# A change to a kernel

A Trainium2 kernel in raw Bass. Each change is traced through the code before it is run; then its result is given, and at the end why.

## The inputs

From the reference program:

~~~python
D_MODEL = 1024
BATCH = 1
SEQ = 512
DEPTH = 1
CHUNK = 64
HEAD_DIM = 64
D_MIX = D_MODEL
LRU_WIDTH = D_MIX // 2
LRU_BLOCKS = LRU_WIDTH // HEAD_DIM
LRU_BLOCK_DIM = LRU_WIDTH // LRU_BLOCKS
CONV_WIDTH = 4
LRU_C = 8.0
SWA_HEADS = D_MIX // 4 // HEAD_DIM
SWA_KV_HEADS = max(SWA_HEADS // 2, 1)
SWA_GROUP = SWA_HEADS // SWA_KV_HEADS
SWA_WIDTH = SWA_HEADS * HEAD_DIM
WINDOW = 128
SWA_NW = WINDOW // CHUNK
SB_HEADS = D_MIX // 4 // HEAD_DIM
SB_WIDTH = SB_HEADS * HEAD_DIM
SB_BLOCK = 128
SPLIT_SIZES = (LRU_WIDTH, LRU_WIDTH, SWA_WIDTH, SWA_KV_HEADS * HEAD_DIM, SWA_KV_HEADS * HEAD_DIM, SB_WIDTH, SB_WIDTH, SB_WIDTH)
PROJ_WIDTH = sum(SPLIT_SIZES)
NUM_BUCKETS = 32
MAX_DISTANCE = 128
N_EXPERTS = 32
TOP_K = 4
D_EXPERT = D_MODEL
SWIGLU_ALPHA = 1.702
SWIGLU_LIMIT = 7.0
MOE_BLOCK = 256
DN_ALPHA = (2 * DEPTH) ** 0.25
DN_BETA = (8 * DEPTH) ** -0.25
LN_EPS = 1e-5
RMS_EPS = 1e-6
kernel_name = 'hybrid_lru_swa_stickbreak_moe_deepnorm'
def setup_inputs(seed: int = 0) -> dict:
    key = jax.random.key(seed)
    k = jax.random.split(key, 32)
    L, D = DEPTH, D_MODEL
    def nrm(i, shape, scale):
        return scale * jax.random.normal(k[i], shape, jnp.float32)
    u = jax.random.uniform(k[31], (L, LRU_WIDTH), jnp.float32, 0.9, 0.999)
    a0 = u ** (1.0 / LRU_C)
    lru_lambda = jnp.log(a0) - jnp.log1p(-a0)
    return {
        'x': nrm(0, (BATCH, SEQ, D), 1.0),
        'ln_in_g': 1.0 + nrm(1, (D,), 0.02),
        'ln_in_b': nrm(2, (D,), 0.02),
        'rel_bias': nrm(3, (NUM_BUCKETS, SWA_HEADS), 0.5),
        'w_in': nrm(4, (L, D, PROJ_WIDTH), D ** -0.5),
        'b_in': nrm(5, (L, PROJ_WIDTH), 0.01),
        'conv_w': nrm(6, (L, CONV_WIDTH, LRU_WIDTH), CONV_WIDTH ** -0.5),
        'conv_b': nrm(7, (L, LRU_WIDTH), 0.01),
        'w_rg_a': nrm(8, (L, LRU_BLOCKS, LRU_BLOCK_DIM, LRU_BLOCK_DIM), LRU_BLOCK_DIM ** -0.5),
        'b_rg_a': nrm(9, (L, LRU_WIDTH), 0.01),
        'w_rg_x': nrm(10, (L, LRU_BLOCKS, LRU_BLOCK_DIM, LRU_BLOCK_DIM), LRU_BLOCK_DIM ** -0.5),
        'b_rg_x': nrm(11, (L, LRU_WIDTH), 0.01),
        'lru_lambda': lru_lambda,
        'sinks': nrm(12, (L, SWA_HEADS), 0.5),
        'grp_gain': 1.0 + nrm(13, (L, D_MIX), 0.02),
        'w_out': nrm(14, (L, D_MIX, D), DN_BETA * D_MIX ** -0.5),
        'b_out': nrm(15, (L, D), 0.01),
        'ln1_g': 1.0 + nrm(16, (L, D), 0.02),
        'ln1_b': nrm(17, (L, D), 0.02),
        'w_router': nrm(18, (L, D, N_EXPERTS), D ** -0.5),
        'b_router': nrm(19, (L, N_EXPERTS), 0.01),
        'w_exp_in': nrm(20, (L, N_EXPERTS, D, 2 * D_EXPERT), D ** -0.5),
        'b_exp_in': nrm(21, (L, N_EXPERTS, 2 * D_EXPERT), 0.01),
        'w_exp_out': nrm(22, (L, N_EXPERTS, D_EXPERT, D), DN_BETA * D_EXPERT ** -0.5),
        'b_exp_out': nrm(23, (L, N_EXPERTS, D), 0.01),
        'ln2_g': 1.0 + nrm(24, (L, D), 0.02),
        'ln2_b': nrm(25, (L, D), 0.02),
    }
def setup_inputs(seed=0):
    import zlib
    import numpy as np
    out = dict(_drawn_inputs(seed))
    spreads = {}
    factors = {'b_rg_a': 24.066,
     'b_rg_x': 8.0,
     'sinks': 7.746,
     'grp_gain': 3.163,
     'b_out': 3.976,
     'b_router': 3.049,
     'b_exp_in': 8.0,
     'b_exp_out': 8.0,
     'ln2_g': 8.094,
     'ln2_b': 7.99}
    for name, (base, spread) in spreads.items():
        noise = np.random.default_rng([zlib.crc32(name.encode()), seed]).standard_normal(out[name].shape)
        drawn = base * np.exp(spread * noise) if base else spread * noise
        out[name] = jnp.asarray(drawn.astype(out[name].dtype))
    for name, factor in factors.items():
        out[name] = (out[name] * factor).astype(out[name].dtype)
    return out
~~~

## The kernel

This version passes the check below. Parts that the changes do not touch are left out, as marked.

~~~python
import math
from contextlib import ExitStack
import concourse.bass as bass
import numpy as np
from concourse import mybir
F32 = mybir.dt.float32
F32R = mybir.dt.float32r
BF16 = mybir.dt.bfloat16
I32 = mybir.dt.int32
ALU = mybir.AluOpType
ACT = mybir.ActivationFunctionType
AX = mybir.AxisListType
P = 128
SEQ = 512
D = 1024
NT = SEQ // P
KD = D // P
LRU_TILES = 4
CHUNK = 64
# ... lines 20 to 22 left out
E = 32
TOPK = 4
F = 1024
SLOTS = 128
# ... lines 27 to 29 left out
SW_LIMIT = 7.0
NEG = -1e30
MORE_PER_EXPERT = SEQ // SLOTS - 1
def most_over():
    best = 0
    for k in range(1, MORE_PER_EXPERT + 1):
        n = min(E, SEQ * TOPK // (SLOTS * k + 1))
        left = min(SEQ * TOPK - n * (SLOTS * k + 1), SEQ) if n < E else 0
# ... lines 38 to 40 left out
RAW = 12
PARTS = 4
CW = 2048
# ... lines 44 to 49 left out
PICKED = 9
SLOTS_AT = 9
BEHIND = 3
FIRST = BEHIND
# ... lines 54 to 64 left out
C_EIOTA = C_REL + NREL
C_TOK = C_EIOTA + E
C_DUMP = C_TOK + NT * PICKED
C_NEG_DUMP = C_DUMP + 1
C_EPS = C_NEG_DUMP + 1
NCONST = C_EPS + 1
# ... lines 71 to 75 left out
V_LAM = V_BX + 4
V_GAIN = V_LAM + 4
# ... lines 78 to 84 stand in the diff
def t5_buckets():
    rel = np.arange(NREL) - (P - 1)
# ... lines 87 to 114 left out
GROUPS = [(512, (0, 1, 2, 3)), (256, (4, 5)), (256, (6, 7))]
NORM_ORDER = [0, 1, 2]
IN_ORDER_K = [k for g in NORM_ORDER for k in GROUPS[g][1]]
# ... lines 118 to 137 left out
def hybrid_layer(nc, t, out):
    ctx = ExitStack()
    with ctx:
        def sem(name):
            return ctx.enter_context(nc.semaphore(name))
        def sb(name, shape, dt=F32, where=ctx):
            return where.enter_context(nc.sbuf_tensor(name, shape, dt))
# ... lines 145 to 147 left out
        acc_dram = dram("acc_dram", [SEQ + P, D])
        rel_dram = dram("rel_dram", [4, CHUNK, NREL])
        bias_dram = dram("bias_dram", [E, 4, 3, 512], BF16)
        psum = ctx.enter_context(nc.psum_tensor("banks", [P, 8, 512], F32))
        cst = sb("cst", [P, NCONST])
        vec = sb("vec", [P, NVEC])
        raw = sb("raw", [P, RAW, CW])
# ... lines 155 to 157 left out
        count = sb("count", [P, E])
        extra = sb("extra", [P, E])
        e_one = sb("e_one", [P, E])
        reach = sb("reach", [P, E])
        ov_int = sb("ov_int", [P, OVER + 1], I32)
        limit = sb("limit", [P, 1])
# ... lines 164 to 195 stand in the diff
        tmp = mb("tmp", [P, SEQ])
        stats = mb("stats", [P, NT, 2, 6])
        mv = mb("mv", [P, NT, 2])
        rstd = mb("rstd", [P, NT])
# ... lines 200 to 211 left out
        w_rt = mb("w_rt", [P, KD, E])
        b_rt = mb("b_rt", [1, E])
        left = mb("left", [P, NT, E])
        hot_b = mb("hot_b", [P, NT, E], BF16)
        strict_b = mb("strict_b", [P, P], BF16)
        ones_b = mb("ones_b", [P, P], BF16)
        cand = mb("cand", [P, NT, E])
        top = mb("top", [P, NT, 8])
        above = mb("above", [P, NT, E])
        level = mb("level", [P, NT, E])
# ... lines 222 to 229 stand in the diff
        prob = affine[:, :, :].rearrange("p a (b c) -> p (a b) c", c=P)
        spare = raw[:, MIX_RAW + 2:RAW, :].rearrange("p s n -> p (s n)")
# ... lines 232 to 250 left out
        sel0 = tmp[:, :].rearrange("p (i s) -> p i s", i=NT)
        t_a, t_x = (raw[:, s, :].rearrange("p (c s) -> p c s", c=LRU_TILES) for s in (MIX_RAW, MIX_RAW + 1))
        rms = [kdup[:, 0, 0:SEQ], kdup[:, 1, 0:SEQ], tmp[:, :]]
        squares = [conv_in[:, c, 0:SEQ] for c in range(4)]
        squares += [vshift[:, 2 * c:2 * c + 2, :, :].rearrange("p a b c -> p (a b c)") for c in range(2)]
        squares += [sbk[:, c, :] for c in range(2)]
# ... lines 257 to 263 stand in the diff
        first_set = sem("first_set")
        param_in = sem("param_in")
# ... lines 266 to 281 left out
        av_ready, av_copied = sem("av_ready"), sem("av_copied")
# ... lines 283 to 287 left out
        out_ready, out_added = sem("out_ready"), sem("out_added")
        var1_ready, std1_ready, h1_ready = sem("var1_ready"), sem("std1_ready"), sem("h1_ready")
# ... lines 290 to 298 stand in the diff
        limit_set = sem("limit_set")
        hi_done, lo_done, chunk_used = sem("hi_done"), sem("lo_done"), sem("chunk_used")
        x0_half_ready, x0_half_hi, x0_half_lo = sem("x0_half_ready"), sem("x0_half_hi"), sem("x0_half_lo")
# ... lines 302 to 313 left out
        def ring_slot(c0):
            return (c0 + MIX_RAW) % RAW
# ... lines 316 to 320 left out
        with mix, nc.Block() as block:
            @block.sync
            def _(sp):
                for i in range(NT):
                    sp.dma_start(x[:, i, :], t["x"][P * i:P * i + P, :]).then_inc(x_in[i], 16)
                for g in range(MIX_CHUNKS):
# ... lines 327 to 331 left out
                    if g == MIX_RAW:
                        sp.dma_start(gain_b, wide(t["ln_in_g"])).then_inc(wide_in, 16)
                        sp.dma_start(shift_b, wide(t["ln_in_b"])).then_inc(wide_in, 16)
                        sp.dma_start(bout_b[:, :], wide(t["b_out"])).then_inc(wide_in, 16)
                        sp.dma_start(w_rt[:, :, :], t["w_router"].rearrange("(k p) e -> p k e", p=P)).then_inc(rt_in, 16)
                        sp.dma_start(b_rt[:, :], t["b_router"]).then_inc(rt_in, 16)
# ... lines 338 to 340 left out
                def ahead(s):
                    e, c = divmod((s - MIX_RAW) % RAW, IN_CHUNKS)
                    sp.dma_start(raw[:, s, :], t["w_exp_in"][e, P * c:P * c + P, :]).then_inc(raw_in[s], 16)
# ... lines 344 to 346 left out
                sp.wait_ge(yn_ready, KD)
# ... lines 348 to 350 left out
                for m in range(3):
                    sp.dma_start(bias_dram[:, :, m, :], bias_parts[E * m:E * m + E, :].rearrange("e (n c) -> e n c", n=4))\
                      .then_inc(table_out, 16)
                for i in range(NT):
                    if i == NT - 1:
                        sp.wait_ge(out_ready, 2 * NT)
                        for s in range(MIX_RAW):
                            ahead(s)
# ... lines 359 to 368 stand in the diff
                act.dma_start(vec[:, :], t["channel_params"]).then_inc(param_in, 16)
                act.dma_start(cst[:, :], t["constants"]).then_inc(cst_in, 16)
                act.wait_ge(first_set, 1)
                act.activation(first[:, :], first[:, :], ACT.Sqrt)
                for i in range(NT):
                    act.wait_ge(var_ready, i + 1)
                    act.activation(rstd[:, i:i + 1], rstd[:, i:i + 1], ACT.Sqrt).then_inc(std_ready, 1)
                act.wait_ge(param_in, 16)
                for k in range(KD):
                    act.wait_ge(hT_ready, k + 1)
                    act.activation(hT[:, k, :], psum[:, k, :], ACT.Identity, scale=vec[:, V_LNG + k:V_LNG + k + 1],
                                   bias=vec[:, V_LNB + k:V_LNB + k + 1]).then_inc(hT_copied, 1)
# ... lines 381 to 383 left out
                def job(name):
# ... lines 385 to 428 left out
                    elif kind == "v":
                        j = c // 2
                        for b in range(2):
                            r = slice(64 * b, 64 * b + 64)
                            src = bank[r, :].rearrange("p (c b q) -> p c b q", b=2, q=CHUNK)
                            at = 4 * CHUNK * (c % 2)
# ... lines 435 to 510 left out
                            act.activation(squares[c], y[:, c, :], ACT.Square).then_inc(y_sq, 1)
                act.wait_ge(bsrc_free, 1)
# ... lines 513 to 540 stand in the diff
                pool.memset(first[:, :], 1.0).then_inc(first_set, 1)
# ... lines 542 to 549 left out
                pool.wait_ge(hT_ready, KD)
# ... lines 551 to 587 left out
            def _(dve):
# ... lines 589 to 637 left out
                def group_norm(g):
# ... lines 639 to 641 left out
                    for c in GROUPS[g][1]:
                        dve.scalar_tensor_tensor(y[:, c, :], y[:, c, :], vec[:, V_GAIN + c:V_GAIN + c + 1],
# ... lines 644 to 649 stand in the diff
                        for b in range(NT):
                            blk = lg[:, KOFF[b]:KOFF[b] + P]
                            last = dve.tensor_tensor(blk, blk, strict, ALU.mult)
                        last.then_inc(sp_ready, 1)
                    elif what == "s":
# ... lines 655 to 657 left out
                        dve.tensor_tensor(z2, z2, psum[:, 5:7, 0:384], ALU.subtract).then_inc(sums_used, 1)
# ... lines 659 to 677 left out
                    elif what == "window":
# ... lines 679 to 700 left out
                        dve.tensor_tensor(prob[:, :, :], prob[:, :, :],
                                          psums[:, :].unsqueeze(2).broadcast_to([P, 16, P]), ALU.mult).then_inc(win_prob, 1)
# ... lines 703 to 723 left out
                        group_norm(n)
# ... lines 725 to 734 stand in the diff
                        dve.drain()
                        dve.bn_stats(stats[:, i, n, :], r)
                    dve.drain()
                    dve.bn_aggr(mv[:, i, :], stats[:, i, :, :])
                    dve.drain()
                    dve.tensor_scalar(rstd[:, i:i + 1], mv[:, i, 1:2], LN_EPS, None, ALU.add).then_inc(var1_ready, 1)
# ... lines 741 to 773 stand in the diff
                flat = "p i e -> p (i e)"
                dve.tensor_tensor_scan(cand[:, :, :].rearrange(flat), restart[:, :, :].rearrange(flat),
                                       level[:, :, :].rearrange(flat), 0.0, ALU.mult, ALU.add)
# ... lines 777 to 781 left out
                dve.tensor_tensor(hot_b[:, :, :], above[:, :, :], level[:, :, :], ALU.add).then_inc(hot_ready, 1)
# ... lines 783 to 793 left out
                def occupants(out, e):
                    iota = cst[:, C_IOTA:C_IOTA + SLOTS].unsqueeze(1).broadcast_to([P, NT, SLOTS])
# ... lines 796 to 801 stand in the diff
                    part = gate_parts[:, :, m, 0:E]
                    dve.tensor_copy(part, gate[:, :, :] if m == 0 else left[:, :, :])
                    dve.drain()
# ... lines 805 to 831 stand in the diff
                for i in range(NT):
                    pe.wait_ge(xn_ready, i + 1)
                    for k in range(KD):
# ... lines 835 to 838 left out
                def job(name):
# ... lines 840 to 858 left out
                    if name[0] == "q":
                        g = int(name[1])
                        tiles = GROUPS[g][1]
# ... lines 862 to 885 left out
                    if name[:2] in ("bv", "sv"):
                        tiles, lo, width, row = (range(2 * half, 2 * half + 2), 0, 256, 128) if name[0] == "b" else (
# ... lines 888 to 929 left out
                def project(i, h, ks):
                    b = sum_bank(i)
                    w = raw[:, 2 * h:2 * h + 2, :].rearrange("p s (k n) -> p s k n", k=KD)
                    for k in ks:
                        if i == 0 and h == 0:
                            pe.wait_ge(yn_ready, IN_ORDER_K.index(k) + 1)
                        if i == 0 and k == IN_ORDER_K[0]:
                            for s in (2 * h, 2 * h + 1):
                                pe.wait_ge(mix_in[s], MIX_FULL[s])
                        last = pe.matmul(psum[:, b + h, :], y[:, k, P * i:P * i + P], w[:, :, k, :], start=(k == IN_ORDER_K[0]),
                                         stop=(k == IN_ORDER_K[-1]))
                    if ks[-1:] == IN_ORDER_K[-1:]:
                        last.then_inc(out_ready, 1)
                for what, n in STEPS:
# ... lines 944 to 948 left out
                    elif what == "rel":
                        pe.wait_ge(rel_in, 16)
                        pe.wait_ge(hT_copied, KD)
# ... lines 952 to 955 left out
                    elif what == "s":
# ... lines 957 to 981 stand in the diff
                    for _ in range(n):
                        pe.matmul(psum[:, 0, 0:P], ident, ones, start=True, stop=True)
                project(0, 0, IN_ORDER_K[EARLY:normed_by(NORM_ORDER[0])])
                pe.wait_ge(job_copied, JOB[f"q{NORM_ORDER[-1]}"])
                project(0, 1, IN_ORDER_K[:normed_by(NORM_ORDER[0])])
                for g in NORM_ORDER[1:]:
# ... lines 988 to 1033 stand in the diff
        glu_lin = eb("glu_lin", [P, 2 * F])
        glu, lin = glu_lin[:, 0:F], glu_lin[:, F:2 * F]
        ye = eb("ye", [P, D])
        b_out = eb("b_out", [P, D])
        a_hi = eb("a_hi", [P, KD, SLOTS], F32R)
        a_lo = eb("a_lo", [P, KD, SLOTS], F32R)
# ... lines 1040 to 1047 stand in the diff
        rank_e = eb("rank_e", [P, NT])
        bias_in = eb("bias_in", [P, 512], BF16)
# ... lines 1050 to 1059 left out
        b_out_in, gateT_ready, gateT_copied = sem("b_out_in"), sem("gateT_ready"), sem("gateT_copied")
        hidden_ready, gated_ready, act_ready = sem("hidden_ready"), sem("gated_ready"), sem("act_ready")
# ... lines 1062 to 1068 stand in the diff
        s = raw[:, MIX_RAW:MIX_RAW + 2, :].rearrange("p a (b n) -> p (a b) n", n=D)
        gain2, shift2 = raw[:, MIX_RAW + 2, 0:D], raw[:, MIX_RAW + 2, D:2 * D]
# ... lines 1071 to 1089 left out
        with ex, nc.Block() as block:
            @block.sync
            def _(sp):
                def load(src, turn, c0):
# ... lines 1094 to 1097 left out
                    sp.wait_ge(lo_done, stream(turn, c0) - (RAW - 1))
# ... lines 1099 to 1251 left out
            def _(pool):
                def held():
                    pool.sem_inc(pool_steps, 1)
                def pick(v, e, base=None):
                    if not (isinstance(v, int) and v <= FIRST):
                        pool.wait_ge(slots_picked, v - FIRST)
# ... lines 1258 to 1269 left out
                def gather(v, col=0):
                    if not (isinstance(v, int) and v < FIRST):
                        pool.wait_ge(slots_ready, v + 1 - FIRST)
                    pool.wait_ge(xT_ready, v)
# ... lines 1274 to 1277 left out
                def scatter(v, col):
                    pool.wait_ge(y_scaled, v + 1)
                    if not is_first(v):
                        pool.wait_ge(scattered, 16 * v)
                    held()
# ... lines 1283 to 1289 stand in the diff
                pool.drain()
                pool.tensor_copy(tok[:, :, :], cst[:, C_TOK:C_TOK + NT * PICKED].rearrange("p (i c) -> p i c", i=NT))
# ... lines 1292 to 1297 stand in the diff
                gather(2)
                def step(i, pick_next=True, gather_next=True):
# ... lines 1300 to 1309 left out
                pool.wait_ge(over_known, 1)
                more = pool.value_load(ov_int[0:1, OVER:OVER + 1], min_val=0, max_val=OVER)
                with pool.If(more > 0):
# ... lines 1313 to 1315 left out
                    pool.wait_ge(over_ready, 1)
# ... lines 1317 to 1331 left out
            def _(dve):
                def part(turn, c0):
# ... lines 1334 to 1337 left out
                    dve.tensor_tensor(lo[:, c0 % PARTS, :], raw[:, ring_slot(c0), :], w_hi.bitcast(F32),
                                      ALU.subtract).then_inc(lo_done, 1)
                def slots(v):
                    dve.wait_ge(slots_picked, v + 1 - FIRST)
# ... lines 1342 to 1354 left out
                    dve.tensor_copy(dst_row[:, :], slot[:, :, 0]).then_inc(slots_ready, 1)
                def x_part(v):
                    dve.wait_ge(x_hi_done, v + 1)
                    dve.tensor_tensor(x_lo[:, :, :], psum[:, 6:8, :].rearrange("p a (b s) -> p (a b) s", s=SLOTS),
                                      x_hi[:, :, :].bitcast(F32), ALU.subtract).then_inc(x_lo_done, 1)
                def a_part(v):
                    dve.wait_ge(a_hi_done, v + 1)
                    dve.tensor_tensor(a_lo[:, :, :], psum[:, 6:8, :].rearrange("p a (b s) -> p (a b) s", s=SLOTS),
                                      a_hi[:, :, :].bitcast(F32), ALU.subtract).then_inc(a_lo_done, 1)
# ... lines 1364 to 1366 left out
                                      ALU.max).then_inc(lin_ready, 1)
                def swiglu(v):
# ... lines 1369 to 1374 stand in the diff
                        dve.drain()
                        dve.scalar_tensor_tensor(extra[:, :], count[:, :], float(SLOTS * k), extra[:, :], ALU.is_gt, ALU.add)
# ... lines 1377 to 1380 left out
                    dve.tensor_copy(ov_int[:, OVER:OVER + 1], reach[:, E - 1:E]).then_inc(over_known, 1)
                part(0, 1)
# ... lines 1383 to 1389 stand in the diff
                x_part(1)
                clip(0)
# ... lines 1392 to 1505 left out
            def _(pe):
# ... lines 1507 to 1528 left out
                def products(turn, c0, bank, banks, steps, s_hi, s_lo, k0, first, closes=False):
# ... lines 1530 to 1536 left out
                    for m in range(steps):
                        k = k0 + m
                        for s, w, new in ((s_hi, w_hi, True), (s_hi, w_lo, False), (s_lo, w_hi, False)):
                            for n in range(banks):
                                at = 512 * (banks * m + n)
# ... lines 1542 to 1655 left out
def laid_out(inputs):
    a = {k: np.asarray(v) for k, v in inputs.items()}
    def cols(v):
        return np.asarray(v, np.float32).reshape(-1, P).T
# ... lines 1660 to 1666 stand in the diff
            r = slice(64 * (n % 2), 64 * (n % 2) + 64)
# ... lines 1668 to 1682 left out
~~~

## The check

Each version is built for the chip and then run in the instruction-level simulator with its race detector on. The run must end, and the outputs must be finite and agree with the reference within bounds. A version can fail by a data race, a semaphore race, a deadlock, NaN or inf, wrong values, a read of memory that it has not written, or a refusal by the build. The simulator fills memory that was never written with NaN and refuses most reads of bytes that still belong to an earlier tile.

## Change 1, to the kernel above

~~~diff
--- before.py
+++ after.py
@@ -78,7 +78,9 @@
 V_SINK = V_GAIN + 8
 V_LNG = V_SINK + 2
 V_LNB = V_LNG + KD
-NVEC = V_LNB + KD
+V_LN1G = V_LNB + KD
+V_LN1B = V_LN1G + KD
+NVEC = V_LN1B + KD
 KEYS = [512, 384, 256, 128]
 KOFF = [0, 512, 896, 1152]
 KALL = 1280
@@ -164,32 +166,34 @@
         gated_limit = sb("gated_limit", [P, 1])
         dst_row = sb("dst_row", [P, BEHIND + 1], I32)
         slot = sb("slot", [P, BEHIND + 1, 2])
+        got_first = sb("got_first", [P, FIRST, 3])
+        row_first = sb("row_first", [P, FIRST])
         ident = cst[:, C_ID:C_ID + P]
         tri = cst[:, C_TRI:C_TRI + P]
         strict = cst[:, C_STRICT:C_STRICT + P]
         ones = cst[:, C_ONES:C_ONES + P]
         first_parts = ExitStack()
-        hi0 = sb("hi0", [P, CW], F32R, first_parts)
         lo0 = sb("lo0", [P, CW], F32R, first_parts)
         x0_hi = sb("x0_hi", [P, KD, SLOTS], F32R, first_parts)
         x0_lo = sb("x0_lo", [P, KD, SLOTS], F32R, first_parts)
+        hi0 = sb("hi0", [P, CW], F32R, first_parts)
         hi1 = sb("hi1", [P, CW], F32R, first_parts)
         first_parts.close()
         mix = ExitStack()
         def mb(name, shape, dt=F32):
             return sb(name, shape, dt, mix)
+        bout_b = mb("bout_b", [P, D])
+        bias_parts = mb("bias_parts", [3 * E, 2 * F], BF16)
+        hT = mb("hT", [P, KD, SEQ])
         y = mb("y", [P, KD, SEQ])
-        hT = mb("hT", [P, KD, SEQ])
         affine = mb("affine", [P, 2, D])
         gain_b, shift_b = affine[:, 0, :], affine[:, 1, :]
         x = mb("x", [P, NT, D])
         sbq = mb("sbq", [P, 4, SEQ])
         vpad = mb("vpad", [P, NT, 4, P])
         qbd = mb("qbd", [P, 2, NCH, P])
-        bout_b = mb("bout_b", [P, D])
         vrow = mb("vrow", [1, 384])
         relb = mb("relb", [BKT, 4])
-        bias_parts = mb("bias_parts", [3 * E, 2 * F], BF16)
         rel_sb = mb("rel_sb", [4, NREL])
         band = mb("band", [P, 2, P])
         band0 = mb("band0", [P, 2, P])
@@ -222,8 +226,9 @@
         restart = mb("restart", [P, NT, E])
         sel_first = mb("sel_first", [P, FIRST, NT, SLOTS], BF16)
         tok_first = mb("tok_first", [P, FIRST, NT, PICKED], BF16)
-        got_first = mb("got_first", [P, FIRST, 3])
-        row_first = mb("row_first", [P, FIRST])
+        wsum = mb("wsum", [P, 2 * E])
+        off_e = mb("off_e", [P, 2, E])
+        shift_e = mb("shift_e", [P, NT, E])
         best = mb("best", [P, NT])
         gsum = mb("gsum", [P, NT])
         first = mb("first", [P, 1])
@@ -257,7 +262,9 @@
         scaled = [sbq[:, 2 * i:2 * i + 2, :].rearrange("p a s -> p (a s)") for i in range(2)]
         scaled += [vpad[:, 2 * i:2 * i + 2, :, :].rearrange("p a b c -> p (a b c)") for i in range(2)]
         scaled_pad = qbd[:, 0, :, :].rearrange("p a b -> p (a b)")
-        h1T = hT
+        h1T = hT[:, 0:4, :].rearrange("p a s -> p (a s)").rearrange("p (k s) -> p k s", k=KD)
+        by_shift = tmp[:, 0:KD * E].rearrange("p (k e) -> p k e", k=KD)
+        logit = cand
         bsrc = qbd[0:3 * E, :, :, :].rearrange("p a b c -> p (a b c)")[:, 0:F]
         x_in = [sem(f"x_in{i}") for i in range(NT)]
         cst_in = sem("cst_in")
@@ -290,9 +297,9 @@
         ln1_in = sem("ln1_in")
         bsrc_in, bsrc_free, table_out = sem("bsrc_in"), sem("bsrc_free"), sem("table_out")
         h1_out = sem("h1_out")
-        acc_scaled, acc_out = sem("acc_scaled"), sem("acc_out")
+        acc_scaled, acc_out, acc_last = sem("acc_scaled"), sem("acc_out"), sem("acc_last")
         h1T_ready, h1T_copied = sem("h1T_ready"), sem("h1T_copied")
-        rt_in, rt_ready = sem("rt_in"), sem("rt_ready")
+        rt_in, rt_ready, rt_folded, rt_sums = sem("rt_in"), sem("rt_ready"), sem("rt_folded"), sem("rt_sums")
         top_ready, top_exp, hot_ready, rank_sums = sem("top_ready"), sem("top_exp"), sem("hot_ready"), sem("rank_sums")
         sel0_ready, sel_first_ready, first_picked = sem("sel0_ready"), sem("sel_first_ready"), sem("first_picked")
         xT_ready = sem("xT_ready")
@@ -359,10 +366,14 @@
                     sp.wait_ge(h1_ready, i + 1)
                     sp.dma_start(h1_dram[P * i:P * i + P, :], x[:, i, :]).then_inc(h1_out, 16)
                     sp.wait_ge(acc_scaled, i + 1)
-                    sp.dma_start(acc_dram[P * i:P * i + P, :], scaled[i]).then_inc(acc_out, 16)
-                sp.dma_start(acc_dram[SEQ:SEQ + P, :], scaled_pad).then_inc(acc_out, 16)
+                    if i == NT - 1:
+                        sp.dma_start(acc_dram[P * i:P * i + P, :], scaled[i]).then_inc(acc_last, 16)
+                    else:
+                        sp.dma_start(acc_dram[P * i:P * i + P, :], scaled[i]).then_inc(acc_out, 16)
+                    if i == 0:
+                        sp.dma_start(acc_dram[SEQ:SEQ + P, :], scaled_pad).then_inc(acc_out, 16)
                 sp.wait_ge(h1_out, 16 * NT)
-                sp.wait_ge(acc_out, 16 * (NT + 1))
+                sp.wait_ge(acc_out, 16 * NT)
                 sp.wait_ge(table_out, 16 * 3)
             @block.scalar
             def _(act):
@@ -513,28 +524,30 @@
                 load_biases(1)
                 act.dma_start(gain_b, wide(t["ln1_g"])).then_inc(ln1_in, 16)
                 act.dma_start(shift_b, wide(t["ln1_b"])).then_inc(ln1_in, 16)
-                for i in range(NT + 1):
-                    if i < NT:
-                        act.wait_ge(var1_ready, i + 1)
-                        act.activation(rstd[:, i:i + 1], rstd[:, i:i + 1], ACT.Sqrt).then_inc(std1_ready, 1)
-                    if i == NT:
-                        act.wait_ge(out_ready, 2 * NT)
+                def std1(i):
+                    act.wait_ge(var1_ready, i + 1)
+                    act.activation(rstd[:, i:i + 1], rstd[:, i:i + 1], ACT.Sqrt).then_inc(std1_ready, 1)
+                for i in range(NT):
+                    if i < NT - 1:
+                        std1(i)
+                    for h in range(2):
+                        act.wait_ge(h1T_ready, 2 * i + h + 1)
+                        act.activation(h1T[:, 4 * h:4 * h + 4, P * (i % 2):P * (i % 2) + P],
+                                       psum[:, 4 + h, :].rearrange("p (k s) -> p k s", k=4), ACT.Copy).then_inc(h1T_copied, 1)
+                    if i == 0:
                         act.wait_ge(raw_in[ring_slot(0)], 16)
                         act.activation(hi0[:, :], raw[:, ring_slot(0), :], ACT.Copy).then_inc(hi_done, 1)
-                    if i:
-                        act.wait_ge(h1T_ready, i)
-                        act.activation(h1T[:, :, P * (i - 1):P * i],
-                                       psum[:, 4:6, :].rearrange("p a (k s) -> p (a k) s", k=4),
-                                       ACT.Copy).then_inc(h1T_copied, 1)
+                    if i == NT - 1:
+                        std1(i)
                 act.wait_ge(top_ready, 1)
                 act.activation(left[:, :, :], left[:, :, :], ACT.Exp).then_inc(top_exp, 1)
                 act.wait_ge(limit_set, 1)
                 act.activation(gated_limit[:, :], limit[:, :], ACT.Gelu_apprx_sigmoid)
-                act.wait_ge(rt_ready, 1)
+                act.wait_ge(out_ready, 2 * NT)
                 act.wait_ge(raw_in[ring_slot(1)], 16)
                 act.activation(hi1[:, :], raw[:, ring_slot(1), :], ACT.Copy).then_inc(hi_done, 1)
                 act.wait_ge(x0_half_ready, 1)
-                act.activation(x0_hi[:, 0:4, :], psum[:, 6, :].rearrange("p (b s) -> p b s", s=SLOTS),
+                act.activation(x0_hi[:, 0:4, :], psum[:, 0:4, 0:SLOTS],
                                ACT.Copy).then_inc(x0_half_hi, 1)
             @block.gpsimd
             def _(pool):
@@ -644,6 +657,18 @@
                                                  rms[g], ALU.mult, ALU.mult).then_inc(yn_ready, 1)
                 for what, n in STEPS:
                     if what == "z":
+                        if n == 0:
+                            dve.wait_ge(rt_in, 32)
+                            dve.wait_ge(param_in, 16)
+                            dve.tensor_tensor(by_shift, w_rt[:, :, :],
+                                              vec[:, V_LN1B:V_LN1B + KD].unsqueeze(2).broadcast_to([P, KD, E]), ALU.mult)
+                            dve.drain()
+                            dve.tensor_tensor(w_rt[:, :, :], w_rt[:, :, :],
+                                              vec[:, V_LN1G:V_LN1G + KD].unsqueeze(2).broadcast_to([P, KD, E]), ALU.mult)
+                            dve.tensor_reduce(wsum[:, E:2 * E], by_shift.rearrange("p k e -> p e k"), AX.X, ALU.add)
+                            dve.drain()
+                            dve.tensor_reduce(wsum[:, 0:E], w_rt[:, :, :].rearrange("p k e -> p e k"), AX.X,
+                                              ALU.add).then_inc(rt_folded, 1)
                         dve.wait_ge(z_logs, n + 1)
                         dve.scalar_tensor_tensor(lg, z, 0.0, lg, ALU.max, ALU.add)
                         dve.drain()
@@ -725,10 +750,34 @@
                 dve.wait_ge(res_ready, 1)
                 for i in range(NT):
                     dve.scalar_tensor_tensor(x[:, i, :], x[:, i, :], ALPHA_DN, bout_b[:, :], ALU.mult, ALU.add)
-                dve.drain()
+                dve.wait_ge(rt_sums, 1)
+                dve.tensor_scalar(off_e[:, 0, :], psum[:, 7, 0:E], -1.0, None, ALU.mult)
+                dve.tensor_copy(off_e[:, 1, :], psum[:, 7, E:2 * E])
+                dve.drain()
+                def gain_shift(i):
+                    dve.tensor_tensor(x[:, i, :], x[:, i, :], gain_b, ALU.mult)
+                    dve.drain()
+                    dve.tensor_tensor(x[:, i, :], x[:, i, :], shift_b, ALU.add).then_inc(h1_ready, 1)
+                def prepare():
+                    dve.wait_ge(table_out, 16 * 3)
+                    dve.wait_ge(hi_done, 1)
+                    dve.tensor_tensor(lo0[:, :], raw[:, ring_slot(0), :], hi0[:, :].bitcast(F32),
+                                      ALU.subtract).then_inc(lo_done, 1)
+                    dve.memset(limit[:, :], SW_LIMIT).then_inc(limit_set, 1)
+                    dve.memset(restart[:, :, :], 1.0)
+                    dve.tensor_copy(strict_b[:, :], strict)
+                    dve.tensor_copy(ones_b[:, :], ones)
+                    for e in range(FIRST):
+                        dve.tensor_copy(tok_first[:, e, :, :], cst[:, C_TOK:C_TOK + NT * PICKED].rearrange("p (i c) -> p i c", i=NT))
+                    dve.memset(dst_row[:, :], 0)
+                    dve.memset(slot[:, :, :], 0.0)
+                    dve.drain()
+                    dve.memset(restart[:, :, 0:1], 0.0)
                 dve.wait_ge(ln1_in, 32)
                 for i in range(NT):
                     for n in range(2):
+                        if (i, n) == (NT - 2, 1):
+                            prepare()
                         dve.wait_ge(out_ready, 2 * i + n + 1)
                         r = x[:, i, 512 * n:512 * n + 512]
                         dve.tensor_tensor(r, r, psum[:, sum_bank(i) + n, :], ALU.add).then_inc(out_added, 1)
@@ -741,33 +790,26 @@
                     dve.wait_ge(std1_ready, i + 1)
                     dve.reciprocal(rstd[:, i:i + 1], rstd[:, i:i + 1])
                     dve.drain()
+                    dve.tensor_scalar(shift_e[:, i, :], off_e[:, 0, :], mv[:, i, 0:1], rstd[:, i:i + 1], ALU.mult, ALU.mult)
+                    dve.drain()
+                    dve.tensor_tensor(shift_e[:, i, :], shift_e[:, i, :], off_e[:, 1, :], ALU.add)
+                    dve.wait_ge(h1T_ready, 2 * (i + 1))
                     dve.tensor_scalar(x[:, i, :], x[:, i, :], mv[:, i, 0:1], rstd[:, i:i + 1], ALU.subtract, ALU.mult)
                     dve.drain()
-                    dve.tensor_tensor(x[:, i, :], x[:, i, :], gain_b, ALU.mult)
-                    dve.drain()
-                    dve.tensor_tensor(x[:, i, :], x[:, i, :], shift_b, ALU.add).then_inc(h1_ready, 1)
-                dve.memset(limit[:, :], SW_LIMIT).then_inc(limit_set, 1)
-                dve.memset(restart[:, :, :], 1.0)
-                dve.tensor_copy(strict_b[:, :], strict)
-                dve.tensor_copy(ones_b[:, :], ones)
-                for e in range(FIRST):
-                    dve.tensor_copy(tok_first[:, e, :, :], cst[:, C_TOK:C_TOK + NT * PICKED].rearrange("p (i c) -> p i c", i=NT))
-                dve.memset(dst_row[:, :], 0)
-                dve.memset(slot[:, :, :], 0.0)
-                dve.drain()
-                dve.memset(restart[:, :, 0:1], 0.0)
-                dve.wait_ge(hi_done, 1)
-                dve.tensor_tensor(lo0[:, :], raw[:, ring_slot(0), :], hi0[:, :].bitcast(F32),
-                                  ALU.subtract).then_inc(lo_done, 1)
+                    if i < NT - 1:
+                        gain_shift(i)
                 dve.wait_ge(rt_ready, 1)
-                logit = psum[:, 6, 0:NT * E].rearrange("p (i e) -> p i e", e=E)
+                for i in range(NT):
+                    dve.scalar_tensor_tensor(logit[:, i, :], psum[:, 6, E * i:E * i + E], rstd[:, i:i + 1], shift_e[:, i, :],
+                                             ALU.mult, ALU.add)
+                dve.drain()
                 for i in range(NT):
                     dve.max(top[:, i, :], logit[:, i, :])
                 dve.drain()
                 fourth = top[:, :, TOPK - 1:TOPK].broadcast_to([P, NT, E])
-                dve.tensor_tensor(above[:, :, :], logit, fourth, ALU.is_gt)
-                dve.tensor_tensor(level[:, :, :], logit, fourth, ALU.is_equal)
-                dve.tensor_tensor(left[:, :, :], logit, top[:, :, 0:1].broadcast_to([P, NT, E]),
+                dve.tensor_tensor(above[:, :, :], logit[:, :, :], fourth, ALU.is_gt)
+                dve.tensor_tensor(level[:, :, :], logit[:, :, :], fourth, ALU.is_equal)
+                dve.tensor_tensor(left[:, :, :], logit[:, :, :], top[:, :, 0:1].broadcast_to([P, NT, E]),
                                   ALU.subtract).then_inc(top_ready, 1)
                 dve.drain()
                 dve.tensor_reduce(best[:, :], above[:, :, :], AX.X, ALU.add)
@@ -796,6 +838,7 @@
                     mine = cand[:, :, e:e + 1].broadcast_to([P, NT, SLOTS])
                     return dve.scalar_tensor_tensor(out, iota, 1.0, mine, ALU.add, ALU.is_equal)
                 occupants(sel0, 0).then_inc(sel0_ready, 1)
+                gain_shift(NT - 1)
                 dve.tensor_tensor(gate[:, :, :], left[:, :, :], gsum[:, :].unsqueeze(2).broadcast_to([P, NT, E]), ALU.mult)
                 dve.drain()
                 for m in range(3):
@@ -805,27 +848,16 @@
                     if m < 2:
                         dve.tensor_tensor(left[:, :, :], gate[:, :, :] if m == 0 else left[:, :, :], part, ALU.subtract)
                         dve.drain()
+                dve.wait_ge(x0_half_hi, 1)
+                dve.tensor_tensor(x0_lo[:, 0:4, :], psum[:, 0:4, 0:SLOTS],
+                                  x0_hi[:, 0:4, :].bitcast(F32), ALU.subtract).then_inc(x0_half_lo, 1)
                 for e in range(FIRST):
                     dve.tensor_copy(tok_first[:, e, :, 6:9], gate_parts[:, :, :, e:e + 1].rearrange("p i m a -> p i (m a)"))
                     last = occupants(sel_first[:, e, :, :], e)
                 last.then_inc(sel_first_ready, 1)
                 dve.tensor_scalar(rank[:, :, 0:E], cand[:, :, :], 1.0, None, ALU.subtract)
-                dve.tensor_copy(count[:, :], psum[:, 2, 0:E])
+                dve.tensor_copy(count[:, :], psum[:, 5, 0:E])
                 dve.memset(e_one[:, :], 1.0)
-                dve.wait_ge(first_picked, 1)
-                dve.tensor_reduce(got_first[:, :, :], psum[:, 4, 0:FIRST * PICKED].rearrange("p (g a b) -> p g a b", a=3, b=3),
-                                  AX.X, ALU.add)
-                dve.drain()
-                dve.tensor_scalar(row_first[:, :], got_first[:, :, 1], cst[:, C_NEG_DUMP:C_NEG_DUMP + 1],
-                                  cst[:, C_DUMP:C_DUMP + 1], ALU.mult, ALU.add)
-                dve.drain()
-                dve.tensor_tensor(slot[:, 0:FIRST, 0], row_first[:, :], got_first[:, :, 0], ALU.add)
-                dve.tensor_copy(slot[:, 0:FIRST, 1], got_first[:, :, 2])
-                dve.drain()
-                dve.tensor_copy(dst_row[:, :], slot[:, :, 0])
-                dve.wait_ge(x0_half_hi, 1)
-                dve.tensor_tensor(x0_lo[:, 0:4, :], psum[:, 6, :].rearrange("p (b s) -> p b s", s=SLOTS),
-                                  x0_hi[:, 0:4, :].bitcast(F32), ALU.subtract).then_inc(x0_half_lo, 1)
             @block.tensor
             def _(pe):
                 pe.wait_ge(cst_in, 16)
@@ -957,25 +989,21 @@
                         suffix_sums(n)
                     elif what == "a":
                         values(n)
-                def project_all(i):
-                    if i >= 2:
-                        pe.wait_ge(out_added, 2 * (i - 1))
+                def turn_sum(i):
                     for h in range(2):
-                        project(i, h, IN_ORDER_K)
-                def turn_h1(i):
-                    pe.wait_ge(h1_ready, i + 1)
-                    if i:
-                        pe.wait_ge(h1T_copied, i)
-                    for k in range(KD):
-                        last = pe.transpose(psum[:, 4 + k // 4, P * (k % 4):P * (k % 4) + P], x[:, i, P * k:P * k + P], ident)
-                    last.then_inc(h1T_ready, 1)
+                        pe.wait_ge(out_added, 2 * i + h + 1)
+                        if i:
+                            pe.wait_ge(h1T_copied, 2 * i + h - 1)
+                        for k in range(4):
+                            last = pe.transpose(psum[:, 4 + h, P * k:P * k + P], x[:, i, P * (4 * h + k):P * (4 * h + k) + P], ident)
+                        last.then_inc(h1T_ready, 1)
                 def route(i):
-                    pe.wait_ge(h1T_copied, i + 1)
-                    pe.wait_ge(rt_in, 32)
                     o = psum[:, 6, E * i:E * i + E]
                     for k in range(KD):
-                        pe.matmul(o, h1T[:, k, P * i:P * i + P], w_rt[:, k, :], start=(k == 0), stop=False)
-                    last = pe.matmul(o, ones[0:1, :], b_rt[:, :], start=False, stop=True)
+                        if k % 4 == 0:
+                            pe.wait_ge(h1T_copied, 2 * i + k // 4 + 1)
+                        last = pe.matmul(o, h1T[:, k, P * (i % 2):P * (i % 2) + P], w_rt[:, k, :], start=(k == 0),
+                                         stop=(k == KD - 1))
                     if i == NT - 1:
                         last.then_inc(rt_ready, 1)
                 def keep_busy(n):
@@ -988,46 +1016,61 @@
                     for h in range(2):
                         project(0, h, [k for k in IN_ORDER_K if k in GROUPS[g][1]])
                 pe.wait_ge(job_copied, len(JOBS))
-                project_all(1)
-                turn_h1(0)
-                project_all(2)
+                pe.wait_ge(rt_folded, 1)
+                pe.wait_ge(av_copied, 2)
+                pe.matmul(psum[:, 7, 0:E], ones, wsum[:, 0:E], start=True, stop=True)
+                pe.matmul(psum[:, 7, E:2 * E], ones, wsum[:, E:2 * E], start=True, stop=False)
+                pe.matmul(psum[:, 7, E:2 * E], ones[0:1, :], b_rt[:, :], start=False, stop=True).then_inc(rt_sums, 1)
+                project(1, 0, IN_ORDER_K)
+                turn_sum(0)
+                project(1, 1, IN_ORDER_K)
+                pe.wait_ge(out_added, 2)
+                project(2, 0, IN_ORDER_K)
                 route(0)
-                turn_h1(1)
-                project_all(3)
+                turn_sum(1)
+                project(2, 1, IN_ORDER_K)
+                pe.wait_ge(out_added, 4)
+                project(3, 0, IN_ORDER_K)
                 route(1)
-                turn_h1(2)
-                pe.wait_ge(out_added, 2 * NT)
-                keep_busy(4)
+                turn_sum(2)
+                project(3, 1, IN_ORDER_K[:4])
                 route(2)
-                turn_h1(3)
-                keep_busy(4)
+                project(3, 1, IN_ORDER_K[4:])
+                turn_sum(3)
+                keep_busy(2)
                 route(3)
-                keep_busy(13)
+                keep_busy(8)
                 pe.wait_ge(hot_ready, 1)
                 for i in range(NT):
                     for j in range(i + 1):
                         pe.matmul(psum[:, 1, E * i:E * i + E], strict_b[:, :] if j == i else ones_b[:, :], hot_b[:, j, :],
                                   start=(j == 0), stop=(j == i))
                 for j in range(NT):
-                    last = pe.matmul(psum[:, 2, 0:E], ones_b[:, :], hot_b[:, j, :], start=(j == 0), stop=(j == NT - 1))
+                    last = pe.matmul(psum[:, 5, 0:E], ones_b[:, :], hot_b[:, j, :], start=(j == 0), stop=(j == NT - 1))
                 last.then_inc(rank_sums, 1)
-                keep_busy(6)
+                keep_busy(4)
                 pe.wait_ge(sel0_ready, 1)
-                for k in range(KD):
-                    if k == 5:
-                        pe.wait_ge(sel_first_ready, 1)
-                        for e in range(FIRST):
-                            at = PICKED * (FIRST - 1 - e)
-                            for i in range(NT):
-                                last = pe.matmul(psum[:, 4, at:at + PICKED], sel_first[:, e, i, :], tok_first[:, e, i, :],
-                                                 start=(i == 0), stop=(i == NT - 1))
-                        last.then_inc(first_picked, 1)
+                pe.wait_ge(h1_ready, NT - 1)
+                def rows_of_first(o, k, tiles):
+                    for i in tiles:
+                        last = pe.matmul(o, x[:, i, P * k:P * k + P], sel0[:, i, :], start=(i == 0), stop=(i == NT - 1))
+                    return last
+                for k in range(4):
+                    rows_of_first(psum[:, k, 0:P], k, range(NT - 1))
+                pe.wait_ge(h1_ready, NT)
+                for k in range(4):
+                    last = rows_of_first(psum[:, k, 0:P], k, [NT - 1])
+                last.then_inc(x0_half_ready, 1)
+                for k in range(4, KD):
+                    last = rows_of_first(psum[:, 7, P * (k - 4):P * (k - 4) + P], k, range(NT))
+                last.then_inc(xT_ready, 1)
+                pe.wait_ge(sel_first_ready, 1)
+                for e in range(FIRST):
+                    at = PICKED * (FIRST - 1 - e)
                     for i in range(NT):
-                        last = pe.matmul(psum[:, 6 + k // 4, P * (k % 4):P * (k % 4) + P], x[:, i, P * k:P * k + P],
-                                         sel0[:, i, :], start=(i == 0), stop=(i == NT - 1))
-                    if k == 3:
-                        last.then_inc(x0_half_ready, 1)
-                last.then_inc(xT_ready, 1)
+                        last = pe.matmul(psum[:, 4, at:at + PICKED], sel_first[:, e, i, :], tok_first[:, e, i, :],
+                                         start=(i == 0), stop=(i == NT - 1))
+                last.then_inc(first_picked, 1)
         ex = ExitStack()
         def eb(name, shape, dt=F32):
             return sb(name, shape, dt, ex)
@@ -1040,8 +1083,8 @@
         x_hi = eb("x_hi", [P, KD, SLOTS], F32R)
         x_lo = eb("x_lo", [P, KD, SLOTS], F32R)
         hi = eb("hi", [P, PARTS, CW], F32R)
+        xg = eb("xg", [P, D])
         lo = eb("lo", [P, PARTS, CW], F32R)
-        xg = eb("xg", [P, D])
         sel = eb("sel", [P, NT, SLOTS], BF16)
         tok = eb("tok", [P, NT, PICKED], BF16)
         got = eb("got", [P, 3])
@@ -1062,7 +1105,7 @@
         aT_ready, a_hi_done, a_lo_done = sem("aT_ready"), sem("a_hi_done"), sem("a_lo_done")
         lin_ready = sem("lin_ready")
         y_scaled, scattered = sem("y_scaled"), sem("scattered")
-        over_known, over_ready, pool_steps = sem("over_known"), sem("over_ready"), sem("pool_steps")
+        rows_set, over_known, over_ready, pool_steps = sem("rows_set"), sem("over_known"), sem("over_ready"), sem("pool_steps")
         y_hi = a_hi[:, :, :].rearrange("p k s -> p (k s)")
         y_lo = a_lo[:, :, :].rearrange("p k s -> p (k s)")
         selT = hi[:, 0, 0:SEQ]
@@ -1283,7 +1326,8 @@
                     pool.indirect_dma_start(acc_dram, bass.IndirectOffsetOnAxis(ap=dst_row[:, col:col + 1], axis=0),
                                             ye[:, :], None, compute_op=ALU.add).then_inc(scattered, 16)
                 pool.wait_ge(h1_out, 16 * NT)
-                pool.wait_ge(acc_out, 16 * (NT + 1))
+                pool.wait_ge(acc_out, 16 * NT)
+                pool.wait_ge(acc_last, 16)
                 pool.memset(bias_in[0:64, :], 0.0)
                 pool.drain()
                 pool.memset(bias_in[64:P, :], 1.0).then_inc(plus_one_set, 1)
@@ -1292,6 +1336,7 @@
                 pool.drain()
                 pool.memset(xg[:, :], 0.0)
                 pool.drain()
+                pool.wait_ge(rows_set, 1)
                 gather(1, 1)
                 pool.memset(one_row[:, :], 1.0).then_inc(one_ready, 1)
                 pick(FIRST, FIRST)
@@ -1369,6 +1414,18 @@
                     dve.drain()
                     dve.wait_ge(gated_ready, v + 1)
                     dve.scalar_tensor_tensor(lin, glu, gated_limit[:, 0:1], lin, ALU.min, ALU.mult).then_inc(act_ready, 1)
+                def first_rows():
+                    dve.wait_ge(first_picked, 1)
+                    dve.tensor_reduce(got_first[:, :, :], psum[:, 4, 0:FIRST * PICKED].rearrange("p (g a b) -> p g a b", a=3, b=3),
+                                      AX.X, ALU.add)
+                    dve.drain()
+                    dve.tensor_scalar(row_first[:, :], got_first[:, :, 1], cst[:, C_NEG_DUMP:C_NEG_DUMP + 1],
+                                      cst[:, C_DUMP:C_DUMP + 1], ALU.mult, ALU.add)
+                    dve.drain()
+                    dve.tensor_tensor(slot[:, 0:FIRST, 0], row_first[:, :], got_first[:, :, 0], ALU.add)
+                    dve.tensor_copy(slot[:, 0:FIRST, 1], got_first[:, :, 2])
+                    dve.drain()
+                    dve.tensor_copy(dst_row[:, :], slot[:, :, 0]).then_inc(rows_set, 1)
                 def over_count():
                     dve.tensor_scalar(extra[:, :], count[:, :], float(SLOTS), None, ALU.is_gt)
                     for k in range(2, MORE_PER_EXPERT + 1):
@@ -1383,7 +1440,10 @@
                 dve.wait_ge(x_hi_done, 1)
                 dve.tensor_tensor(x0_lo[:, 4:KD, :], psum[:, 7, :].rearrange("p (b s) -> p b s", s=SLOTS),
                                   x0_hi[:, 4:KD, :].bitcast(F32), ALU.subtract).then_inc(x_lo_done, 1)
+                first_rows()
                 for q in range(2, IN_CHUNKS + AHEAD - 1):
+                    if q == PARTS:
+                        dve.wait_ge(acc_last, 16)
                     part(0, q)
                     if q == TURN_AT:
                         over_count()
@@ -1660,7 +1720,8 @@
     conv_w = a["conv_w"][0]
     vecs = [cols(a["b_in"][0]), cols(conv_w.reshape(-1)), cols(a["conv_b"][0]), cols(a["b_rg_a"][0]),
             cols(a["b_rg_x"][0]), cols(a["lru_lambda"][0]), cols(a["grp_gain"][0]),
-            np.repeat(a["sinks"][0].reshape(2, 2), 64, axis=1).T, cols(a["ln_in_g"]), cols(a["ln_in_b"])]
+            np.repeat(a["sinks"][0].reshape(2, 2), 64, axis=1).T, cols(a["ln_in_g"]), cols(a["ln_in_b"]),
+            cols(a["ln1_g"][0]), cols(a["ln1_b"][0])]
     w_rg = np.zeros((P, LRU_TILES, 2, P), np.float32)
     for g, name in enumerate(("w_rg_a", "w_rg_x")):
         for n in range(8):
~~~

### Trace

1. Hunks in order.
 - `NVEC` grows by 16 columns (`V_LN1G`, `V_LN1B`), fed in `laid_out`.
 - `got_first` and `row_first` become persistent. `first_parts` becomes lo0, x0_hi, x0_lo, hi0, hi1. `mix` now starts bout_b, bias_parts, hT, y.
 - `wsum`, `off_e` and `shift_e` are new. `h1T` becomes half of hT, `by_shift` lies in tmp, and `logit` is `cand`.
 - Semaphores `acc_last`, `rt_folded`, `rt_sums` and `rows_set` are new. The last `acc_dram` store moves from `acc_out` to `acc_last`.
 - ACT copies h1T by halves, with hi0 after tile 0. DVE folds ln1 into w_rt, runs `prepare()` early, and delays `gain_shift(3)`.
 - PE uses `turn_sum`, new routing, the count in bank 5, rows of the first expert in banks 0-3 and 7, and `first_picked` last.
 - In `ex`, xg moves before lo. Pool waits for `acc_last` and `rows_set`. DVE runs `first_rows` and waits for `acc_last` at `q == PARTS`.

2. Router algebra. With gain g and shift b, the logit is rstd·(x·gW) − rstd·mean·sum(gW) + sum(bW) + b_rt. `off_e[:,0]` is −sum(gW), `shift_e` multiplies it by mean and rstd and adds `off_e[:,1]`, and the final `scalar_tensor_tensor` multiplies bank 6 by rstd. `by_shift` reads the unscaled w_rt, and a drain precedes the scaling. The second drain precedes the reduction of scaled w_rt. `wsum` holds per-partition sums, and the `ones` matmul adds them over partitions. The formula closes. Whether tmp is otherwise in use at step "z" rests partly on omitted lines.

3. Transposes, i=0. `turn_sum(0)` waits for out_added 1, then 2, and increments h1T_ready to 1 and 2. ACT copies the halves into columns 0:128. For i=1, h=0 waits for h1T_copied 1 and h=1 waits for 2: each bank is drained. For i=2, ACT rewrites columns 0:128 after h1T_ready 5, and PE issues `turn_sum(2)` after `route(0)`. The Trainium skill states that matmuls complete in program order, so the old half has been read. For i=3, `route(3)` waits for 7 and 8. DVE rewrites x[i] only after h1T_ready 2(i+1), so the transposes saw the raw sums. These closures are in the printed waits.

4. Could the chain deadlock? At (2,1) DVE enters `prepare()`, which waits for table_out 48 and hi_done 1. The table stores precede SP's tile loop. ACT gives hi_done after tile 0's copies, without needing tile 2's second half. Its raw chunk is loaded by SP; the issuing line is not printed. ACT's `std1(3)` comes after tile 3's copies, which need only out_added 8, and DVE gives that before waiting for std1_ready 4. No printed cycle exists.

5. First-part aliases, in KiB from the common base. lo0 0-8, x0_hi 8-12, x0_lo 12-16, hi0 16-24, hi1 24-32. In mix: bout_b 0-4, bias_parts 4-8 (2048 bf16 = 4096 bytes), hT 8-24, y 24-40. lo0 is written after `table_out` and after DVE's own bout_b reads and their drain. hi0 covers hT[4:8], whereas h1T uses only 8-16; PE passed `job_copied` before `turn_sum(0)`, so ACT's h1T_ready wait covers the projections. hi1 covers y[0:4], and ACT waits for `out_ready, 2 * NT`. x0_hi lies on h1T, and x0_half_ready comes after `route(3)`. These hold.

6. PSUM tail. The ranks are in bank 1 and the count in bank 5. Banks 0-3 are rewritten for the first rows only after sel0_ready, which follows DVE's use of the ranks. Bank 4's last ACT copy is before `route(3)`. `first_rows` reads bank 4 in the second block; the first PE banks there are in omitted lines. `gather(1, 1)` waits for `rows_set`, so dst_row is set for it.

7. Now the late store. SP issues `sp.dma_start(acc_dram[P * i:P * i + P, :], scaled[i]).then_inc(acc_last, 16)` for i=3 and at its end waits only for h1_out 64, `acc_out, 16 * NT` and table_out. acc_out gets tiles 0, 1, 2 and the pad: 4·16 = 64, a consistent count. It leaves the read of `scaled[3]` open past the block, and an engine join is not a DMA completion: the Trainium skill gives the completion semaphore as the ordering for a DMA.

8. Where does `scaled[3]` lie? Continuing mix: y 24-40, affine 40-48 (2·1024·4), x 48-64, sbq 64-72 (4·512·4), vpad 72-80 (4·4·128·4), then qbd from 80. `scaled[2]` is vpad[:, 0:2], 72-76; `scaled[3]` is vpad[:, 2:4], 76-80.

9. What covers 76-80 in `ex`? glu_lin 0-8, ye 8-12, b_out 12-16, a_hi 16-20, a_lo 20-24, x_hi 24-28, x_lo 28-32, hi 32-64 (4·2048·4), xg 64-68, lo 68-100. The lo slots are 0: 68-76, 1: 76-84, 2: 84-92, 3: 92-100. So `scaled[3]` falls in lo slot 1.

10. Who first writes slot 1? DVE in the second block begins with `part(0, 1)`, whose body is `dve.tensor_tensor(lo[:, c0 % PARTS, :], ...)` with 1 % 4 = 1, hence 76-84. The guard is `if q == PARTS: dve.wait_ge(acc_last, 16)`, reached at q=4, which is slot 0. Trips: part(0,1) slot 1, part(0,2) slot 2, part(0,3) slot 3, part(0,4) slot 0 behind the wait. The guard protects slot 0, whose bytes 68-76 hold scaled[1] and scaled[2], already covered by acc_out.

11. Is there another order edge? `acc_last` is new, and its printed waits are Pool's and this one. Pool's wait precedes its gathers, but `part(0, 1)` needs only the chunk and the hi part; hi1 was made in the first block. The omitted lines of `part` predate `acc_last`. The tile-3 store is also late, since `gain_shift(NT - 1)` now follows `occupants(sel0, 0)`. The subtraction can overwrite scaled[3] while the DMA still reads it.

12. Does stacking direction alter this? If tiles grew downward, scaled[3] would be at depth 72-76 and would meet lo slot 3 (depth 68-76), written by part(0,3), still before q=4. The overlap remains unguarded.

13. Other new neighbours in `ex`. xg over scaled[0] is zeroed by Pool after acc_out 64. b_out now overlaps x0_lo, and ye overlaps x0_hi; x0 is used by the first chunks of turn 0, and the b_out load's wait is in omitted lines, so that place is left open.

14. Weighing: arithmetic, router waits and PSUM reuse appear sound. The unordered pair is SP's DMA read of `scaled[3]` against DVE's write of lo slot 1, with no happens-before edge on any schedule. A possible b_out overlap would also be a race. The forecast is a data race reported at `part(0, 1)`.

Verdict before the run: it fails with a data race (chance of passing: 13 in 100).

### Result

The version failed with a data race.

~~~text
RaceCondition: Single-core race (core 0)
WRITE(lo) without proper synchronization with prior op READ(vpad) that updates acc_last to 16, but this WRITE only waited on acc_last >= 0. The prior op is SDMA packets on HWDGE queue of SP (qSPDynamicHW) engines 0,1,2,3,4,5,6,7,8,9,10,11,12,13,14,15 (#49 on engine 0).
Prior Instruction I-122 :  SP DMACopy wait:S[acc_scaled]>=4 out=[dt.float32@acc_dram_set+393216:[[1024, 128], [1, 1024]]] in=[dt.float32@vpad_set+1024:[[2048, 128], [1, 1024]]] queue=qSPDynamicHW mode=Copy oob_is_err=True cce_op=AluOpType.bypass single_packet=False ant_dge_precooked=True  update:S[acc_last]+=16
Current Instruction I-2624 : DVE TensorTensor wait:S[hi_done]>=2 out=[dt.float32r@lo_set+2048:[[8192, 128], [1, 2048]]] in=[dt.float32@raw_set+10240:[[24576, 128], [1, 2048]], dt.float32@hi1_set:[[2048, 128], [1, 2048]]] op=AluOpType.subtract  update:S[lo_done]++1
~~~

## Trying a fix

Steps 8 to 10 found this fault: I-122 is the tile-3 store reading `vpad` from element 1024, and I-2624 is `part(0, 1)` writing `lo` slot 1 at element 2048. The wait for `acc_last` must move from `q == PARTS` to before `part(0, 1)`.

~~~diff
--- before.py
+++ after.py
@@ -1437,4 +1437,5 @@
                     dve.tensor_tensor(extra[:, :], reach[:, :], extra[:, :], ALU.subtract)
                     dve.tensor_copy(ov_int[:, OVER:OVER + 1], reach[:, E - 1:E]).then_inc(over_known, 1)
+                dve.wait_ge(acc_last, 16)
                 part(0, 1)
                 dve.wait_ge(x_hi_done, 1)
@@ -1443,6 +1444,4 @@
                 first_rows()
                 for q in range(2, IN_CHUNKS + AHEAD - 1):
-                    if q == PARTS:
-                        dve.wait_ge(acc_last, 16)
                     part(0, q)
                     if q == TURN_AT:
~~~

The count of 16 is the full increment of the only DMA on `acc_last`, so its read of `scaled[3]` ends before slot 1 is written, and later parts follow on the same engine. SP issued that store in the first block, so the wait closes no cycle. Space is unchanged. The open risks are `b_out` over `x0_lo` and the reuse of bank 4 before `first_rows`, which rest on left-out lines and may show only now. Chance of passing: 77 in 100.

The patched version passed the check.

The run bears out that the read of `scaled[3]` had to be ordered before `part(0, 1)`; no new fault showed (not run on a chip). The patch cures the fault and keeps `acc_last`. It gives up overlap: the second block's DVE work up to q = 3, `first_rows()` included, now stands behind the store. "must move" is too strong: SP waiting for `acc_last` at the first block's end would also order it. The forecast's `b_out` and bank 4 risks rested on left-out lines.

## Why change 1 failed

The deciding rule is from the Trainium skill's DMA engines page: the ordering for a DMA is its completion semaphore, whose full count shows that the DMA is done. Before the change the tile-3 store counted in `acc_out`, and SP ended the first block waiting for `16 * (NT + 1)`, so the read was closed before the second block. A chip would be exposed as well: an early overwrite would put wrong rows in `acc_dram` (not run).

The trace in hindsight. The forecast before the first run was right, down to the place, `part(0, 1)`. Steps 7 to 10 decided it.

Step 4 says tile 3's copies "need only out_added 8"; `turn_sum(3)` also waits for `h1T_copied` 5 and 6. ACT gives both with tile 2's copies, so the absence of a cycle stands.

Steps 2, 4, 6 and 13 rested partly on left-out lines. The b_out and x0_lo overlap of step 13 also stands in the patched version, which passed, so the checker did not object there.

To carry over. When a DMA's completion moves to a new semaphore that is waited for later, compute which bytes its source shares with later buffers, and check that the wait is ordered before every later write to exactly those bytes, not only before a write to a neighbouring slot.
